# A change to a kernel

A Trainium2 kernel in raw Bass. Each change is traced through the code before it is run; then its result is given, and at the end why.

## The inputs

From the reference program:

~~~python
D_MODEL = 2048
BATCH = 1
SEQ = 256
DEPTH = 2
PLE_DIM = 256
D_FF = 4 * D_MODEL
NORM_EPS = 1e-6
ROPE_THETA = 500000.0
ROPE_FRACTION = 4
QBLK = 128
A_WIDTH = D_MODEL // 2
A_DV = 128
A_HEADS = A_WIDTH // A_DV
A_DC = A_DV // 2
A_IN = 3 * A_WIDTH
DIFF_SUBLN_EPS = 1e-5
B_WIDTH = D_MODEL // 2
B_HEAD = 64
B_HEADS = B_WIDTH // B_HEAD
DECAY_LORA = max(32, int(round(1.8 * D_MODEL ** 0.5 / 32)) * 32)
AAA_LORA = max(32, int(round(1.8 * D_MODEL ** 0.5 / 32)) * 32)
GATE_LORA = max(32, int(round(0.6 * D_MODEL ** 0.8 / 32)) * 32)
B_IN = 3 * B_WIDTH + DECAY_LORA + AAA_LORA + GATE_LORA
LNX_EPS = 64e-5
AB_IN = A_IN + B_IN
C_HEADS = 16
C_HEAD_DIM = D_MODEL // C_HEADS
C_KV_HEADS = 4
C_REP = C_HEADS // C_KV_HEADS
C_WIDTH = C_HEADS * C_HEAD_DIM
IDX_HEADS = 16
IDX_DIM = 64
TOPK_MAX = 256
LN_EPS = 1e-6
C_IN = C_WIDTH + 2 * C_KV_HEADS * C_HEAD_DIM + IDX_HEADS * IDX_DIM + IDX_DIM + IDX_HEADS
kernel_name = 'hybrid_diffattn_rwkv7_dsa_block'
~~~

The reference program's inputs, by name, type and shape:

~~~text
x: float32 [1, 256, 2048]
p: float32 [2, 1, 256, 256]
positions: int32 [1, 256]
mix_pre_g: float32 [2, 2048]
mix_post_g: float32 [2, 2048]
mlp_pre_g: float32 [2, 2048]
mlp_post_g: float32 [2, 2048]
w_mlp_up: float32 [2, 2048, 8192]
w_mlp_down: float32 [2, 8192, 2048]
w_ple_proj: float32 [2, 256, 2048]
w_ple_gate: float32 [2, 2048, 2048]
ple_post_g: float32 [2, 2048]
ab_w_in: float32 [1, 2048, 6592]
ab_w_out: float32 [1, 2048, 2048]
diff_lq1: float32 [1, 64]
diff_lk1: float32 [1, 64]
diff_lq2: float32 [1, 64]
diff_lk2: float32 [1, 64]
diff_subln_g: float32 [1, 128]
rwkv_mu: float32 [1, 3520]
rwkv_w0: float32 [1, 1024]
rwkv_w2: float32 [1, 96, 1024]
rwkv_a0: float32 [1, 1024]
rwkv_a2: float32 [1, 96, 1024]
rwkv_g2: float32 [1, 256, 1024]
rwkv_k_k: float32 [1, 1024]
rwkv_k_a: float32 [1, 1024]
rwkv_r_k: float32 [1, 16, 64]
rwkv_lnx_g: float32 [1, 1024]
rwkv_lnx_b: float32 [1, 1024]
c_w_in: float32 [1, 2048, 4176]
c_w_out: float32 [1, 2048, 2048]
idx_k_g: float32 [1, 64]
idx_k_b: float32 [1, 64]
~~~

## The kernel

This version passes the check below. Parts that the changes do not touch are left out, as marked.

~~~python
from contextlib import ExitStack, contextmanager
import math
import numpy as np
import concourse.bass as bass
from concourse import mybir
F32 = mybir.dt.float32
F32R = mybir.dt.float32r
BF16 = mybir.dt.bfloat16
I32 = mybir.dt.int32
ALU = mybir.AluOpType
ACT = mybir.ActivationFunctionType
AX = mybir.AxisListType
P = 128
T = 256
TT = T // P
D = 2048
KT = D // P
# ... lines 18 to 26 left out
C_HEADS, C_KV, C_HD = 16, 4, 128
IDX_H, IDX_D = 16, 64
C_IN = C_HEADS * C_HD + 2 * C_KV * C_HD + IDX_H * IDX_D + IDX_D + IDX_H
# ... lines 30 to 33 left out
CH = 64
NEG = -1e30
TAKEN = -3e38
W = 512
# ... lines 38 to 40 left out
def plan_slabs(plan):
    base, s = {}, 0
    for st in plan:
# ... lines 44 to 51 left out
        self.eng, self.sem, self.n, self.extra = eng, sem, 0, 0
# ... lines 53 to 63 left out
def build(nc, A, plan=FULL):
    base = plan_slabs(plan)
    ctx = ExitStack()
    sems = {}
    def sem(name):
        if name not in sems:
            sems[name] = ctx.enter_context(nc.semaphore(name))
        return sems[name]
# ... lines 72 to 78 left out
    psum = ctx.enter_context(nc.psum_tensor("psum", [P, 8 * 512], F32))
    bank = [psum[:, i * 512:(i + 1) * 512] for i in range(8)]
    h = at("h", [P, TT, D], F32, 0)
    uTh = at("uTh", [P, KT, T], F32R, 16)
    uTl = at("uTl", [P, KT, T], F32R, 32)
# ... lines 84 to 86 left out
    ident = at("ident", [P, P], F32, 112)
# ... lines 88 to 200 left out
    counts = {"m_sq": lambda st: 0 if st.endswith("_in") else 8,
# ... lines 202 to 208 left out
              "ev_ab_in": lambda st: 0, "ev_c_in": lambda st: 0,
              "h_sq": lambda st: 8 if st in GAIN else 0, "rstd": lambda st: 1 if st in GAIN else 0}
    for kind in ("xT", "xT_hi", "xT_lo"):
# ... lines 212 to 220 left out
    def mark(kind, st, v):
        before = order[:order.index(st)] if st in order else order
        return sem(kind), sum(counts[kind](a) for a in before) + v
    landed = [sem(f"landed{q}") for q in range(4)]
    hi_ready, lo_ready = sem("hi_ready"), sem("lo_ready")
    mm_used = sem("mm_used")
    def load_slab(sp, s, w, col, n, first=False):
        for q in range(4):
            if not first:
                sp.wait_ge(mm_used, 4 * s - 3 + q)
            sp.dma_start(raw[:, q, :, 0:n], w[q][:, :, bass.ds(col, n)]).then_inc(landed[q], 16)
    def split_hi(act, s, q, n=W):
        act.wait_ge(landed[q], 16 * (s + 1))
        act.activation(whi[:, q, :, 0:n], raw[:, q, :, 0:n], ACT.Copy).then_inc(hi_ready, 1)
    def split_lo(dve, s, q, n=W):
# ... lines 236 to 243 stand in the diff
                xl = lhs[1][:, 4 * q + k, tt * P:(tt + 1) * P]
                hi, lo = whi[:, q, k, 0:n], wlo[:, q, k, 0:n]
                pe.matmul(o, xh, hi, start=(q == 0 and k == 0), stop=False)
                pe.matmul(o, xh, lo, start=False, stop=False)
                last = pe.matmul(o, xl, hi, start=False, stop=(q == 3 and k == 3))
        return last
    def mm_slab(pe, s, par_, n=W, free=None, before=None, lhs=(uTh, uTl)):
        if free:
            pe.wait_ge(*free)
        for q in range(4):
            if before:
                before(q)
            pe.wait_ge(lo_ready, 4 * s + q + 1)
            mm_chunk(pe, q, par_, n, range(TT), lhs).then_inc(mm_used, 1)
    def mm_last_slab(pe, s, par_, free, before=None, lhs=(uTh, uTl)):
        pe.wait_ge(*free)
        for q in range(2):
            pe.wait_ge(lo_ready, 4 * s + q + 1)
            mm_chunk(pe, q, par_, W, range(TT), lhs).then_inc(mm_used, 1)
        if before:
            before()
        pe.wait_ge(lo_ready, 4 * s + 4)
        mm_chunk(pe, 2, par_, W, (0,), lhs)
        mm_chunk(pe, 3, par_, W, (0,), lhs).then_inc(sem("tile_mm"), 1)
        for q in (2, 3):
            mm_chunk(pe, q, par_, W, (1,), lhs).then_inc(mm_used, 1)
    def T_pe(pe, st, src, ready, b):
        for pr in range(2):
            g = 2 * b + pr
            if g >= 4:
                pe.wait_ge(*mark("xT_lo", st, g - 3))
            if g == 3 and st == order[0]:
                pe.wait_ge(sem("gpre_ready"), 1)
            for kk in range(2):
                for tt in range(TT):
                    if pr == 0 and kk == 0:
                        pe.wait_ge(*ready(tt, b))
# ... lines 281 to 283 left out
            last.then_inc(sem("xT"), 1)
    def T_act(act, st, b, gain=None):
        for pr in range(2):
            g = 2 * b + pr
            act.wait_ge(*mark("xT", st, g + 1))
# ... lines 289 to 292 left out
            last.then_inc(sem("xT_hi"), 1)
    def T_dve(dve, st, b, gain=None):
        for pr in range(2):
            g = 2 * b + pr
            dve.wait_ge(*mark("xT_hi", st, g + 1))
            for kk in range(2):
                k = 2 * g + kk
                x = bank[4 + g % 4][:, kk * T:(kk + 1) * T]
                if gain is None:
                    last = dve.tensor_tensor(uTl[:, k, :], x, uTh[:, k, :].bitcast(F32), ALU.subtract)
                else:
                    last = dve.scalar_tensor_tensor(out=uTl[:, k, :], in0=x, scalar=gpre[:, gain, k:k + 1],
                                                    in1=uTh[:, k, :].bitcast(F32), op0=ALU.mult,
                                                    op1=ALU.subtract)
            last.then_inc(sem("xT_lo"), 1)
    def pe_first(pe, st, s, par_, src, ready, n=W, free=None):
        T_pe(pe, st, src, ready, 0)
        def before(q):
            for b in (q + 1,) if q < 3 else ():
                T_pe(pe, st, src, ready, b)
            pe.wait_ge(*mark("xT_lo", st, 2 * q + 2))
        mm_slab(pe, s, par_, n, free, before)
    def act_first(act, st, s, n, gain, squares=None):
        first = st == order[0]
        for b in range(4):
            if not first and b == 0:
                split_hi(act, s, 2, n)
            T_act(act, st, b, gain)
            if first:
                split_hi(act, s, b, n)
            if squares and b:
                squares(b - 1)
            if not first and b == 1:
                split_hi(act, s, 3, n)
        if squares:
            squares(3)
    GROUPS = ((0, 0), (0, 1), (1, 0), (1, 1), (0, 2), (1, 2), (0, 3), (1, 3))
    def G_pe(pe, st, g):
        tt, b = GROUPS[g]
        if g >= 4:
            pe.wait_ge(*mark("xT_lo", st, g - 3))
# ... lines 334 to 336 left out
        last.then_inc(sem("xT"), 1)
    def G_out(eng, st, g, gain, high):
        tt, b = GROUPS[g]
        eng.wait_ge(*mark("xT" if high else "xT_hi", st, g + 1))
# ... lines 341 to 357 left out
        last.then_inc(sem("xT_hi" if high else "xT_lo"), 1)
    def pe_tiled_first(pe, st, s, par_, n, free):
        lhs = (uTh, uTl)
        def chunk(q, tiles, groups):
            pe.wait_ge(lo_ready, 4 * s + q + 1)
            pe.wait_ge(*mark("xT_lo", st, groups))
# ... lines 364 to 380 left out
        chunk(0, (1,), 3).then_inc(mm_used, 1)
        G_pe(pe, st, 4)
        G_pe(pe, st, 5)
        chunk(1, (1,), 4).then_inc(mm_used, 1)
# ... lines 385 to 388 left out
        chunk(2, range(TT), 6).then_inc(mm_used, 1)
        chunk(3, range(TT), 8).then_inc(mm_used, 1)
# ... lines 391 to 449 left out
    def tail_act(act, st, tt, early=True):
        s = base[st] + {"mlp": 31, "ple": 3}.get(st[:3], 3)
        x, mb = bank[2 * (s % 2) + tt][:], m[:, tt, 3 * W:4 * W]
# ... lines 453 to 463 left out
        if not early or tt == 0:
            if kept:
                act.activation(mb, x, ACT.Copy).then_inc(sem("m_out" if tt else "tile_out"), 1)
# ... lines 467 to 474 left out
    def tail_dve(dve, st, tt):
# ... lines 476 to 478 left out
        if st.startswith("mlp"):
            s = base[st] + 31
            dve.wait_ge(*((mm_used, 4 * s + 4) if tt else mark("tile_mm", st, 1)))
# ... lines 482 to 519 left out
    def square(act, x, total, signal, i, prev=None):
# ... lines 521 to 524 left out
        return act.activation(junk[:], x, ACT.Square, accum_out=total).then_inc(signal, 1)
# ... lines 526 to 552 left out
    def h_gain_pool(pool, st, prev):
        pool.wait_ge(*mark("gpost", prev, 16))
        for b in range(3):
# ... lines 556 to 558 left out
            for tt in range(TT):
                mb = m[:, tt, b * W:(b + 1) * W]
                pool.tensor_tensor(mb, mb, gpost[:, b * W:(b + 1) * W], ALU.mult).then_inc(sem("m_gained"), 1)
# ... lines 562 to 570 left out
    def free_of(st, i):
        if i >= 2:
            return mark(read_out[st][0], st, read_out[st][1] * (i - 1))
        if prv[st] is None:
            return None
        name, by, v = read_out[prv[st]]
        return mark(name, prv[st], by * (v + i))
# ... lines 578 to 580 left out
    def pool_setup(pool):
# ... lines 582 to 590 left out
        keep(ident[:], [[-1, P]], 1, 0, ALU.not_equal, 1.0).then_inc(sem("consts"), 1)
# ... lines 592 to 603 left out
        pool.tensor_tensor(c_id[:], *both(ident[:]), ALU.add).then_inc(sem("consts"), 1)
# ... lines 605 to 625 left out
    def act_setup(act):
        act.wait_ge(sem("gpre_T"), 1)
        act.activation(gpre[:], bank[7][:, 0:4 * KT], ACT.Copy).then_inc(sem("gpre_ready"), 1)
# ... lines 629 to 631 left out
    def step(fn, eng, s, st, nn, done, n=None, mid=None, skip=False, tail=False):
# ... lines 633 to 666 left out
    def mlp_pe(pe, l, Q):
        st = f"mlp{l}"
        s = base[st] + 8 * Q
        par_ = lambda r: (base[st] + r) % 2
# ... lines 671 to 694 left out
    def mlp_act(act, l, Q):
        st = f"mlp{l}"
        first = isinstance(Q, int) and Q == 0
        final = isinstance(Q, int) and Q == 3
        for r in range(8):
            s, j, par_ = base[st] + 8 * Q + r, r % 4, (base[st] + r) % 2
            def relu():
                act.wait_ge(mm_used, 4 * s + 4)
# ... lines 703 to 718 left out
    def mlp_dve(dve, l, Q):
        st = f"mlp{l}"
        first = isinstance(Q, int) and Q == 0
        final = isinstance(Q, int) and Q == 3
        for r in range(8):
            s, j, par_ = base[st] + 8 * Q + r, r % 4, (base[st] + r) % 2
# ... lines 725 to 730 left out
            def add():
                dve.wait_ge(mm_used, 4 * s + 4)
# ... lines 733 to 746 left out
    def ple_high(act, st, k):
        if k < 2:
            act.wait_ge(*mark("ple_in", st, 32))
            act.activation(wple_hi[:, k, 0:3 * W], wple[:, k, 0:3 * W], ACT.Copy).then_inc(sem("ple_hi"), 1)
        else:
            act.wait_ge(*mark("pT_mm", st, 1))
            act.activation(pTh[:].rearrange("p k t -> p (k t)"), bank[7][:], ACT.Copy).then_inc(sem("ple_hi"), 1)
# ... lines 754 to 763 left out
        before = 2 * ((s - 1) % 2)
# ... lines 765 to 774 left out
        for tt, b in enumerate(emb_banks(j, s)):
# ... lines 776 to 784 left out
        for tt, b in enumerate(emb_banks(j, s)):
            last = act.activation(emb[:, tt, j * W:(j + 1) * W], bank[b][:], ACT.Copy)
        last.then_inc(sem("emb_out"), 1)
    def w3_high(act, st):
        act.wait_ge(*mark("ple_in", st, 48))
        for k in range(2):
            act.activation(w3_hi[k][:], w3[:, k, :], ACT.Copy).then_inc(sem("ple_hi"), 1)
# ... lines 792 to 809 left out
        for tt in range(TT):
# ... lines 811 to 813 left out
        st = f"ple{l}"
# ... lines 815 to 824 left out
    def ple_act(act, l):
        st = f"ple{l}"
        act_tiled_first(act, st, base[st], W, None)
        for j in range(4):
            s = base[st] + j
            def sigmoid():
                act.wait_ge(mm_used, 4 * s + 4)
# ... lines 832 to 839 left out
        st = f"ple{l}"
# ... lines 841 to 852 left out
    def out_keep_act(act, st, j, done):
        s = base[st] + j
        act.wait_ge(mm_used, done)
        if j == 0:
            act.wait_ge(*mark("xT", st, 8))
        for tt in range(TT):
            square(act, bank[2 * (s % 2) + tt][:], ssq[:, tt, j:j + 1], *mark("m_sq", st, 2 * j + tt + 1))
        for tt in range(TT):
            last = act.activation(m[:, tt, j * W:(j + 1) * W], bank[2 * (s % 2) + tt][:], ACT.Copy)
        last.then_inc(sem("m_out"), 1)
    def out_act(act, st):
        s = base[st]
        if st == "ab_out":
# ... lines 866 to 869 left out
            split_hi(act, s, 2)
            split_hi(act, s, 3)
            T_act(act, st, 2)
            T_act(act, st, 3)
            split_hi(act, s + 1, 0)
            split_hi(act, s + 1, 1)
            split_hi(act, s + 1, 2)
            split_hi(act, s + 1, 3)
            out_keep_act(act, st, 0, 4 * s + 6)
# ... lines 879 to 886 stand in the diff
                 mid=(lambda: ple_high(act, nxt[st], 0)) if j == 2 else None)
            if j == 2:
                ple_high(act, nxt[st], 1)
                ple_high(act, nxt[st], 2)
    def out_dve(dve, link, st):
        s = base[st]
        if st == "ab_out":
            out_norm_dve(dve, link, 0, 4)
            T_dve(dve, st, 0)
            out_norm_dve(dve, link, 1, 0)
            out_norm_dve(dve, link, 1, 1)
            T_dve(dve, st, 1)
# ... lines 899 to 901 left out
            split_lo(dve, s, 2)
            out_norm_dve(dve, link, 1, 4)
            out_norm_dve(dve, link, 1, 5)
            split_lo(dve, s, 3)
            T_dve(dve, st, 2)
            T_dve(dve, st, 3)
            for q in range(4):
# ... lines 909 to 919 stand in the diff
            if j == 2:
                ple_low(dve, nxt[st], 1)
                ple_low(dve, nxt[st], 2)
    def out_pair_pe(pe, st, src, ready):
        T_pe(pe, st, src, ready, 0)
        for v in range(2):
            for q in range(4):
                j, kc = OUT_CHUNKS[v][q]
                s = base[st] + j
                if v == 0 and q == 0:
                    T_pe(pe, st, src, ready, 1)
                if v == 0 and q == 2:
                    pe.wait_ge(sem("y_out"), 2)
                if v == 0 and q == 3:
                    T_pe(pe, st, src, ready, 2)
                    T_pe(pe, st, src, ready, 3)
                pe.wait_ge(*mark("xT_lo", st, 2 * kc + 2))
                pe.wait_ge(lo_ready, 4 * (base[st] + v) + q + 1)
                for k in range(4):
                    for tt in range(TT):
                        o = bank[2 * (s % 2) + tt][:]
                        xh = uTh[:, 4 * kc + k, tt * P:(tt + 1) * P]
                        xl = uTl[:, 4 * kc + k, tt * P:(tt + 1) * P]
                        hi, lo = whi[:, q, k, :], wlo[:, q, k, :]
                        pe.matmul(o, xh, hi, start=(kc == 0 and k == 0), stop=False)
                        pe.matmul(o, xh, lo, start=False, stop=False)
                        last = pe.matmul(o, xl, hi, start=False, stop=(kc == 3 and k == 3))
                last.then_inc(mm_used, 1)
    def out_pe(pe, st, src, ready):
        if st == "ab_out":
# ... lines 950 to 960 stand in the diff
        for w in first_waits:
            pe.wait_ge(*w)
        for g, items in enumerate(groups):
            if g >= len(banks):
                o = g - len(banks)
                pe.wait_ge(sem(f"{name}_out{o % 2}"), o // 2 + 1)
            for i, x in enumerate(items):
                rows = x.shape[1]
                last = pe.transpose(bank[banks[g % len(banks)]][0:rows, i * P:(i + 1) * P], x, ident[:])
            last.then_inc(sem(f"{name}_tr"), 1)
    def tr_out(eng, name, outs, banks, me):
        for g, (o, rows, c0, c1) in enumerate(outs):
            if g % 2 == me:
                eng.wait_ge(sem(f"{name}_tr"), g + 1)
                x = bank[banks[g % len(banks)]][0:rows, c0:c1]
                ins = eng.activation(o, x, ACT.Copy) if me == 0 else eng.tensor_copy(o, x)
# ... lines 977 to 990 left out
        for tt in range(TT):
# ... lines 992 to 1025 left out
        st, b = "ab_in", base["ab_in"]
# ... lines 1027 to 1046 left out
    def ab_in_act(act):
        st, b = "ab_in", base["ab_in"]
        act_first(act, st, b, W, GAIN[st], x_squares(act, st))
        for i, (dst, col, n) in enumerate(ab_slabs):
# ... lines 1051 to 1069 left out
            act.wait_ge(mm_used, 4 * s + 4)
# ... lines 1071 to 1076 left out
            if i == 1:
                trig_act(act)
                act.wait_ge(sem("lam_sums"), 1)
                act.activation(lam[:, 0:2], lam[:, 0:2], ACT.Exp).then_inc(sem("lam_exp"), 1)
# ... lines 1081 to 1094 left out
    def ab_in_pool(pool):
# ... lines 1096 to 1099 left out
        pool.wait_ge(*mark("xT", "ab_in", 8))
# ... lines 1101 to 1104 left out
        for i, (_, col, n) in enumerate(ab_slabs[R0:]):
# ... lines 1106 to 1114 left out
            if i == LAST:
                pool.wait_ge(mm_used, 4 * (base["ab_in"] + N_AB))
# ... lines 1117 to 1123 left out
        done, before = sem(f"shifted{slot}"), shift_at(i)[0]
# ... lines 1125 to 1132 left out
    def kk_pool(pool):
# ... lines 1134 to 1137 left out
        pool.tensor_tensor(kk0, kv.rearrange("p t (f c) -> p t f c", f=2),
                           p_kk[:].rearrange("p (f c) -> p f c", f=2).unsqueeze(1).broadcast_to([P, TT, 2, W]),
                           ALU.mult).then_inc(sem("kk"), 1)
        pool.wait_ge(sem("kk"), 1)
        pool.memset(loraT[LW:LW + 1, 0:2, :], 1.0).then_inc(sem("ones"), 1)
        pool.wait_ge(sem("ones"), 1)
        for tt in range(TT):
            if tt:
                pool.wait_ge(sem("kk_sum"), 1)
            pool.tensor_tensor(kk_sq[:].rearrange("p (f c) -> p f c", f=2), kk0[:, tt], kk0[:, tt],
                               ALU.mult).then_inc(sem("kk"), 1)
    def kk_sum_dve(dve, tt):
        dve.wait_ge(sem("kk"), 2 + tt)
# ... lines 1151 to 1157 left out
    def kk_norm_pool(pool):
        pool.wait_ge(sem("kk_norm"), 1)
        for tt in range(TT):
            for f in range(2):
                x = kk0[:, tt, f].rearrange("p (h c) -> p h c", c=BH)
                pool.tensor_tensor(x, x, nrm[:, tt, 8 * f:8 * f + 8].unsqueeze(2).broadcast_to([P, 8, BH]),
                                   ALU.mult).then_inc(sem("kk"), 1)
    def lora_weights_pool(pool):
        for dst, w, b in ((w2, "rwkv_w2", "rwkv_w0"), (a2, "rwkv_a2", "rwkv_a0")):
            pool.dma_start(dst[0:LW, :], A[w][0]).then_inc(sem("lora_in"), 16)
            pool.dma_start(dst[LW:LW + 1, :], A[b][0].unsqueeze(0)).then_inc(sem("lora_in"), 16)
        pool.dma_start(g2[:], A["rwkv_g2"][0].rearrange("(k p) n -> p k n", p=P)).then_inc(sem("g2_in"), 16)
    def lora_params_pool(pool):
        pool.wait_ge(mm_used, 4 * (base["ab_in"] + N_AB) - 3)
# ... lines 1172 to 1180 left out
        before, mu_ = shift_at(i)
# ... lines 1182 to 1195 left out
        last = rope(dve, link, x, tt, 0, HALF_A, rt)
# ... lines 1197 to 1201 left out
        st, b = "ab_in", base["ab_in"]
# ... lines 1203 to 1259 left out
    def head_transposes_act(act, hd):
        act.wait_ge(sem("qk_tr"), hd + 1)
        act.activation(qkT[:], bank[4], ACT.Copy).then_inc(sem("qkT"), 1)
# ... lines 1263 to 1267 left out
        for tt, cols, _ in PARTS3:
# ... lines 1269 to 1282 left out
        for tt, cols, _ in PARTS3:
# ... lines 1284 to 1286 left out
    def head_exp_act(act, hd):
# ... lines 1288 to 1290 left out
        for tt, cols, _ in PARTS3:
            for c in range(2):
                i = 2 * tt + c
                act.activation(pe_[:, c, cols], sm[:, c, cols], ACT.Exp, bias=mx[:, 1, i:i + 1],
                               accum_out=mx[:, 2, i:i + 1]).then_inc(sem("a_exp"), 1)
# ... lines 1296 to 1302 left out
        for tt, cols, _ in PARTS3:
# ... lines 1304 to 1319 left out
    def head_weights_act(act, hd):
        act.wait_ge(sem("a_wT_tr"), hd + 1)
        act.activation(atT[:], bank[7][:, 0:3 * P], ACT.Copy).then_inc(sem("a_wT"), 1)
    def head_values_pe(pe, hd):
        pe.wait_ge(sem("a_wT"), hd + 1)
        for tt, _, n in PARTS3:
# ... lines 1326 to 1329 left out
    def head_out_act(act, hd):
        act.wait_ge(sem("a_pv"), hd + 1)
        act.activation(za[:, :, hd * P:(hd + 1) * P], bank[5][:, 0:T], ACT.Copy).then_inc(sem("a_y"), 1)
# ... lines 1333 to 1344 left out
        for tt in range(TT):
# ... lines 1346 to 1359 left out
    def lora_out_act(act, tt):
# ... lines 1361 to 1364 left out
        act.activation(loraT[:, 2:4, t], b2[:, 2:4, :], ACT.Copy).then_inc(sem("lora_T"), 1)
# ... lines 1366 to 1374 left out
        for tt in range(TT):
# ... lines 1376 to 1380 left out
        for tt in range(TT):
# ... lines 1382 to 1404 left out
    blocks = lambda b: pair_of(b).rearrange("p (i c) -> p i c", c=CH)
# ... lines 1406 to 1416 left out
    def rwkv_pool(pool):
        pool.wait_ge(mm_used, 4 * (base["ab_in"] + N_AB))
        pool.dma_start(lnx_g[:], A["rwkv_lnx_g"][0].partition_broadcast(P)).then_inc(sem("lnx_in"), 16)
        pool.dma_start(lnx_b[:], A["rwkv_lnx_b"][0].partition_broadcast(P)).then_inc(sem("lnx_in"), 16)
        for tt in range(TT):
# ... lines 1422 to 1519 left out
        tt, h_ = c // 2, c % 2
# ... lines 1521 to 1530 left out
        tt, h_ = c // 2, c % 2
# ... lines 1532 to 1539 left out
        tt, h_ = c // 2, c % 2
# ... lines 1541 to 1558 left out
        tt, h_ = c // 2, c % 2
# ... lines 1560 to 1650 left out
    def rwkv_act(act):
# ... lines 1652 to 1654 left out
        act.activation(ex1[0][:], sums(4), ACT.Exp, scale=dec).then_inc(sem("ex"), 1)
        act.activation(ex2[0][:], sums(4), ACT.Exp, scale=-dec).then_inc(sem("ex"), 1)
        act.wait_ge(sem("cum"), 2)
        act.activation(ex1[1][:], sums(6), ACT.Exp, scale=dec).then_inc(sem("ex"), 1)
        act.wait_ge(sem("cum"), 3)
        act.activation(ex3[0][:], sums(0), ACT.Exp, scale=dec).then_inc(sem("ex"), 1)
        act.activation(ex2[1][:], sums(6), ACT.Exp, scale=-dec).then_inc(sem("ex"), 1)
        act.wait_ge(sem("cum"), 4)
        act.activation(ex3[1][:], sums(2), ACT.Exp, scale=dec).then_inc(sem("ex"), 1)
# ... lines 1664 to 1685 left out
    def x_out_of(act, tt):
        for g in range(8):
            act.wait_ge(sem("x_tr"), 8 * tt + g + 1)
            act.activation(x_outs[tt][g].rearrange("p k t -> p (k t)"), bank[XB[tt][g % len(XB[tt])]],
                           ACT.Copy).then_inc(sem("x_out"), 1)
    def gate_out(act, tt, hf, b):
        act.wait_ge(sem("rw_gm"), 2 * tt + hf + 1)
        act.activation(gv[tt][:, hf * 512:hf * 512 + 512], bank[b], ACT.Copy).then_inc(sem("rw_g"), 1)
# ... lines 1694 to 1700 left out
    def x_out_act(act, c):
        act.wait_ge(sem("x_mm"), c + 1)
        for s_ in range(2 if c == 3 else 1):
            act.activation(Xs[half(c % 2), 512 * s_:512 * s_ + 512], bank[X_BANK[c // 2] + s_][half(c % 2), :],
                           ACT.Copy).then_inc(sem(f"x_out{s_}"), 1)
    def u_out_act(act, c):
        for s_ in range(2 if c == 3 else 1):
            act.wait_ge(sem("u_mm"), 2 * c + 1 + s_)
            act.activation(Us[half(c % 2), 512 * s_:512 * s_ + 512], bank[X_BANK[c // 2] + s_][half(c % 2), :],
                           ACT.Copy).then_inc(sem(f"u_out{s_}"), 1)
    def y_out_act(act, tt):
        act.wait_ge(sem("y_mm"), tt + 1)
        act.activation(zb[:, tt, 0:BW].rearrange("p (a s c) -> p s a c", s=2, c=CH),
                       pair_of(Y_BANK).rearrange("p (s a c) -> p s a c", s=2, c=CH), ACT.Copy).then_inc(sem("y_out"), 1)
    a4 = lambda x: x[:].rearrange("p t (f c) -> p t f c", f=2)
    def rwkv_early_dve(dve, link):
        dve.wait_ge(sem("rw_sig"), 4)
        dve.wait_ge(sem("ka_rk_in"), 32)
        dve.wait_ge(sem("kk"), 7)
# ... lines 1720 to 1723 left out
    def rwkv_dve(dve, link):
        for tt in range(TT):
# ... lines 1726 to 1759 left out
        dve.tensor_reduce(bon[:], heads4(rkr[:]), AX.X, ALU.add).then_inc(sem("bon"), 1)
# ... lines 1761 to 1820 left out
    def st_dve(dve, c):
        dve.wait_ge(sem("s_mm"), c + 1)
        dve.tensor_tensor(ST[:, c % 2], bank[S_BANK[c]].rearrange("p (a c) -> p a c", c=CH),
                          WL[:, :, c:c + 1].broadcast_to([P, 8, CH]), ALU.mult).then_inc(sem("st_upd"), 1)
# ... lines 1825 to 1848 left out
    C1, C2 = C_HEADS * C_HD, C_HEADS * C_HD + C_KV * C_HD
    C3 = C2 + C_KV * C_HD
    C4 = C3 + IDX_H * IDX_D
    C5 = C4 + IDX_D
    zc = at("zc", [P, TT, C_IN], F32, 120)
    qTc = at("qTc", [P, C_HEADS, T], F32, 153)
    kTc = at("kTc", [P, C_KV, T], F32, 169)
# ... lines 1856 to 1858 left out
    mb = at("mb", [P, TT, T], F32, 184)
    rl_ = at("rl_", [P, 2, 2, T], F32, 186)
    smc = at("smc", [P, 2, 2, T], F32, 190)
    pc = at("pc", [P, 2, 2, T], F32, 194)
    pcT = at("pcT", [P, 2, 4, P], F32, 198)
    kid = at("kid", [P, TT, P], F32, 202)
    rtc = at("rtc", [P, 4, 256], F32, 203)
    mxc = at("mxc", [P, 2, 8], F32, 152.625)
    rlc = at("rlc", [P, 4, 2], F32, 152.75)
    m8 = at("m8", [P, 8], F32, 152.8125)
    ikg = at("ikg", [P, 2, IDX_D], F32, 190)
    wis = at("wis", [P, TT, IDX_H], F32, 190.5)
    ki2 = at("ki2", [P, TT, IDX_D], F32, 191)
    lns = at("lns", [P, 4], F32, 191.5)
    c_slabs = [(C3 + j * C_W, C_W) for j in range(3)] + [(C1, W)] + [(j * W, W) for j in range(4)] + [(C2, W)]
    N_C = len(c_slabs)
    T_LN, T_QI, T_UNITS, T_TOPK = 13, 18, 20, 28
# ... lines 1876 to 1881 stand in the diff
            for g in range(4):
                for j, hp in enumerate((2 * g, 2 * g + 1)):
                    for tt in range(TT):
                        last = pe.transpose(bank[4 + g][:, (2 * j + tt) * P:(2 * j + tt + 1) * P],
                                            zc[:, tt, C3 + hp * P:C3 + (hp + 1) * P], ident[:])
                last.then_inc(sem("qi_tr"), 1)
        if t == T_QI + 1:
            pe.wait_ge(sem("qi_out"), 1)
            for tt in range(TT):
                last = pe.transpose(bank[4][:, tt * P:(tt + 1) * P], kid[:, tt, :], ident[:])
            last.then_inc(sem("qi_tr"), 1)
        if T_UNITS <= t < T_UNITS + nu // 2:
            for i in (2 * (t - T_UNITS), 2 * (t - T_UNITS) + 1):
                tt, hp = c_units[i]
                nk = (tt + 1) * P
# ... lines 1897 to 1899 left out
                    pe.wait_ge(sem("i_relu"), i - 1)
                for j in range(2):
                    r = slice(64 * j, 64 * j + 64)
                    last = pe.matmul(bank[4 + 2 * (i % 2) + j][:, 0:nk], qiT[r, hp, tt * P:(tt + 1) * P], kiT[r, 0:nk],
                                     start=True, stop=True)
# ... lines 1905 to 1910 stand in the diff
                if n >= 2:
                    pe.wait_ge(sem("qc_out"), 2 * n - 2)
                col = c_slabs[i][0]
                for g in range(2):
                    for j in range(2):
                        for tt in range(TT):
                            c = col + (2 * g + j) * P
                            last = pe.transpose(bank[b + g][:, (2 * j + tt) * P:(2 * j + tt + 1) * P],
                                                zc[:, tt, c:c + P], ident[:])
                    last.then_inc(sem("qc_tr"), 1)
    def c_side_act(act, t):
        if t == T_QI:
            for g in range(4):
                act.wait_ge(sem("qi_tr"), g + 1)
                act.activation(qiT[:, 2 * g:2 * g + 2, :], bank[4 + g], ACT.Copy).then_inc(sem("qi_out"), 1)
        if t == T_QI + 1:
            act.wait_ge(sem("qi_tr"), 5)
            act.activation(kiT[:], bank[4][:, 0:T], ACT.Copy).then_inc(sem("qi_out"), 1)
        if T_UNITS <= t < T_UNITS + nu // 2:
            for i in (2 * (t - T_UNITS), 2 * (t - T_UNITS) + 1):
                tt, hp = c_units[i]
                nk = (tt + 1) * P
# ... lines 1933 to 1936 left out
                x = psum[:, b0:b0 + 1024].rearrange("p (c k) -> p c k", c=2)[:, :, 0:nk]
                act.activation(rl_[:, i % 2, :, 0:nk], x, ACT.Relu).then_inc(sem("i_relu"), 1)
        for n, (i, _, t_tr, b) in enumerate(qk_blocks):
            if t == t_tr:
                for g in range(2):
                    act.wait_ge(sem("qc_tr"), 2 * n + g + 1)
                    o = kTc[:, 2 * g:2 * g + 2, :] if n == 0 else qTc[:, 4 * (n - 1) + 2 * g:4 * (n - 1) + 2 * g + 2, :]
                    act.activation(o, bank[b + g], ACT.Copy).then_inc(sem("qc_out"), 1)
    def c_side_dve(dve, link, t):
# ... lines 1946 to 1948 left out
        if t == T_LN:
            dve.wait_ge(sem("ev_c_in"), 3)
# ... lines 1951 to 1974 left out
        for n, (i, t_rope, _, _) in enumerate(qk_blocks):
            if t == t_rope:
                dve.wait_ge(sem("ev_c_in"), i + 1)
# ... lines 1978 to 1988 left out
        if T_UNITS <= t < T_UNITS + nu // 2:
            for i in (2 * (t - T_UNITS), 2 * (t - T_UNITS) + 1):
                tt, hp = c_units[i]
                nk = (tt + 1) * P
                dve.wait_ge(sem("i_relu"), i + 1)
                for j in range(2):
                    w_, sc, y = wis[:, tt, 2 * hp + j:2 * hp + j + 1], score[:, tt, 0:nk], rl_[:, i % 2, j, 0:nk]
                    if hp + j == 0:
# ... lines 1997 to 2001 left out
        if t - T_TOPK in range(4 * TT):
            tt, part = (t - T_TOPK) // 4, (t - T_TOPK) % 4
            nk = (tt + 1) * P
            sc, ca = score[:, tt, 0:nk], causal[:, T - nk:T]
            if part == 0:
                link(dve.tensor_tensor(sc, sc, ca, ALU.add))
            for _ in range(TOPK // 32):
                link(dve.max(m8[:], sc))
                link(dve.match_replace(sc, m8[:], sc, TAKEN))
# ... lines 2011 to 2016 stand in the diff
        for i in range(1, N_C):
            mm_slab(pe, b + i, (b + i) % 2, c_slabs[i][1], (sem("ev_c_in"), i - 1) if i > 1 else free_of(st, 1),
                    lambda q: c_side_pe(pe, 4 * i + q))
    def c_in_side(fn, side, eng, st, keep):
        b = base[st]
        for i in range(N_C):
# ... lines 2023 to 2027 left out
            for q in (0, 1):
                fn(eng, s + 1, q, c_slabs[i + 1][1] if i + 1 < N_C else W)
                if q == 1 and keep:
                    keep(i)
                if i:
                    side(4 * i + q + 3)
    def c_in_act(act):
        st, b = "c_in", base["c_in"]
        act_tiled_first(act, st, b, c_slabs[0][1], GAIN[st])
# ... lines 2037 to 2042 stand in the diff
                last = act.activation(zc[:, tt, col:col + n], bank[2 * ((b + i) % 2) + tt][:, 0:n], ACT.Copy,
                                      scale=rstd_h[:, tt:tt + 1])
            last.then_inc(sem("ev_c_in"), 1)
        c_in_side(split_hi, lambda t: c_side_act(act, t), act, st, keep)
    def c_in_dve(dve, link):
        st, b = "c_in", base["c_in"]
        dve_tiled_first(dve, link, st, b, c_slabs[0][1], GAIN[st])
        dve.wait_ge(sem("trig"), 2)
        c_in_side(split_lo, lambda t: c_side_dve(dve, link, t), dve, st, None)
    def c_pool(pool):
# ... lines 2053 to 2151 stand in the diff
                              y[:, tt, b * W:(b + 1) * W])
    def y_ready(st):
        if st == "ab_out":
            return lambda tt, b: (sem("ya_done"), tt + 1) if b < 2 else (sem("yb_done"), 2 * tt + b - 1)
        return lambda tt, b: (sem("c_y"), nu)
    mats = {"ab_in": A["ab_w_in"][0], "ab_out": A["ab_w_out"][0], "c_in": A["c_w_in"][0], "c_out": A["c_w_out"][0]}
# ... lines 2158 to 2160 left out
    def _(sp):
# ... lines 2162 to 2164 left out
        for st in order:
            b = base[st]
# ... lines 2167 to 2196 left out
            else:
# ... lines 2198 to 2201 left out
                for j in range(4):
                    if st == "ab_out" and j < 2:
                        for q in range(4):
                            jj, kc = OUT_CHUNKS[j][q]
                            sp.wait_ge(mm_used, 4 * (b + j) - 3 + q)
# ... lines 2207 to 2215 left out
        for tt in range(TT):
# ... lines 2217 to 2222 left out
    def _(pool):
        pool_setup(pool)
        for st in order:
# ... lines 2226 to 2232 left out
            if not st.endswith("_in"):
                g = {"ab_out": A["mix_post_g"][0], "c_out": A["mix_post_g"][1], "mlp0": A["mlp_post_g"][0],
                     "mlp1": A["mlp_post_g"][1], "ple0": A["ple_post_g"][0], "ple1": A["ple_post_g"][1]}[st]
                pool.wait_ge(*mark("xT_lo", st, 8))
# ... lines 2237 to 2251 left out
        for st in order:
# ... lines 2253 to 2269 left out
        for tt in range(TT):
# ... lines 2271 to 2277 left out
        for st in order:
# ... lines 2279 to 2296 left out
        for tt in range(TT):
# ... lines 2298 to 2303 left out
    def _(pe):
        pe.wait_ge(sem("consts"), 1)
        pe.wait_ge(sem("gpre_in"), 32)
        pe.transpose(bank[7][:, 0:4 * KT], g_rows[:], ident[0:4 * KT, 0:4 * KT]).then_inc(sem("gpre_T"), 1)
        for st in order:
# ... lines 2309 to 2336 left out
~~~

## The check

Each version is built for the chip and then run in the instruction-level simulator with its race detector on. The run must end, and the outputs must be finite and agree with the reference within bounds. A version can fail by a data race, a semaphore race, a deadlock, NaN or inf, wrong values, a read of memory that it has not written, or a refusal by the build. The simulator fills memory that was never written with NaN and refuses most reads of bytes that still belong to an earlier tile.

## Change 1, to the kernel above

~~~diff
--- before.py
+++ after.py
@@ -236,8 +236,8 @@
         dve.wait_ge(hi_ready, 4 * s + q + 1)
         dve.tensor_tensor(wlo[:, q, :, 0:n], raw[:, q, :, 0:n], whi[:, q, :, 0:n].bitcast(F32),
                           ALU.subtract).then_inc(lo_ready, 1)
-    def mm_chunk(pe, q, par_, n, tiles, lhs):
-        for k in range(4):
+    def mm_chunk(pe, q, par_, n, tiles, lhs, blocks=range(4)):
+        for k in blocks:
             for tt in tiles:
                 o = bank[2 * par_ + tt][:, 0:n]
                 xh = lhs[0][:, 4 * q + k, tt * P:(tt + 1) * P]
@@ -879,8 +879,6 @@
             split_hi(act, s + 2, 0)
             split_hi(act, s + 2, 1)
             out_keep_act(act, st, 1, 4 * s + 8)
-        else:
-            act_first(act, st, s, W, None)
         for j in range(2 if st == "ab_out" else 0, 4):
             step(split_hi, act, s + j, st, W if j < 3 else next_width(st),
                  lambda: out_keep_act(act, st, j, 4 * (s + j) + 4), skip=(j == 0), tail=(j == 3),
@@ -909,11 +907,6 @@
                 split_lo(dve, s + 1, q)
             split_lo(dve, s + 2, 0)
             split_lo(dve, s + 2, 1)
-        else:
-            for b in range(4):
-                T_dve(dve, st, b)
-                if b >= 2:
-                    split_lo(dve, s, b)
         for j in range(2 if st == "ab_out" else 0, 4):
             step(split_lo, dve, s + j, st, W if j < 3 else next_width(st), None, skip=(j == 0), tail=(j == 3),
                  mid=(lambda: ple_low(dve, nxt[st], 0)) if j == 2 else None)
@@ -950,11 +943,9 @@
             out_pair_pe(pe, st, src, ready)
         for j in range(2 if st == "ab_out" else 0, 4):
             s = base[st] + j
-            if j == 0:
-                pe_first(pe, st, s, s % 2, src, ready, W, free_of(st, 0))
-            elif j < 3:
+            if 0 < j < 3:
                 mm_slab(pe, s, s % 2, W, free_of(st, j), lambda q: pin_pe(pe, nxt[st]) if j == 2 and q == 3 else None)
-            else:
+            elif j == 3:
                 mm_last_slab(pe, s, s % 2, free_of(st, j))
     QB = (4, 5, 6, 7)
     def tr_pe(pe, name, groups, banks, first_waits=()):
@@ -1876,6 +1867,8 @@
     qk_blocks = [(3, 17, 29, 4), (4, 21, 30, 6), (5, 25, 32, 4), (6, 29, 33, 6), (7, 33, 35, 4)]
     c_units = [(tt, hp) for tt in range(TT) for hp in range(8)]
     nu = len(c_units)
+    a_units = [(tt, 2 * b + p_) for b in range(4) for tt in range(TT) for p_ in range(2)]
+    SC_BANK, PT_BANK, PV_BANK, ZT_BANK = (6, 7), (4, 5), 2, (3, 3, 3, 3, 3, 3, 4, 5)
     def c_side_pe(pe, t):
         if t == T_QI:
             pe.wait_ge(sem("qi_roped"), 1)
@@ -1905,6 +1898,10 @@
                 last.then_inc(sem("i_mm"), 1)
         for n, (i, _, t_tr, b) in enumerate(qk_blocks):
             if t == t_tr:
+                if n == 4:
+                    pe.wait_ge(sem("qc_out"), 2 * n)
+                    c_scores_pe(pe, 0)
+                    c_scores_pe(pe, 1)
                 pe.wait_ge(sem("qc_roped"), n + 1)
                 if n == 0:
                     pe.wait_ge(sem("i_relu"), nu)
@@ -2011,6 +2008,9 @@
             if part == 3:
                 link(dve.tensor_scalar(mb[:, tt, 0:nk], sc, TAKEN / 2, NEG, ALU.is_gt, ALU.mult))
                 link(dve.tensor_tensor(mb[:, tt, 0:nk], mb[:, tt, 0:nk], ca, ALU.add))
+                if tt == 1:
+                    c_mask_dve(dve, 0)
+                    c_mask_dve(dve, 1)
     def c_in_pe(pe):
         st, b = "c_in", base["c_in"]
         pe_tiled_first(pe, st, b, b % 2, c_slabs[0][1], free_of(st, 0))
@@ -2037,6 +2037,9 @@
         def keep(i):
             if i == 0:
                 act.wait_ge(*mark("rstd", st, 1))
+            if i == N_C - 1:
+                c_exp_act(act, 0)
+                c_exp_act(act, 1)
             act.wait_ge(mm_used, 4 * (b + i) + 4)
             col, n = c_slabs[i]
             for tt in range(TT):
@@ -2053,99 +2056,171 @@
         pool.wait_ge(sem("ev_c_in"), 1)
         for i, n in enumerate(("idx_k_g", "idx_k_b")):
             pool.dma_start(ikg[:, i, :], A[n][0].partition_broadcast(P)).then_inc(sem("ikg_in"), 16)
+    def unit(u):
+        tt, hp = a_units[u]
+        return tt, hp, (tt + 1) * P
+    def c_scores_pe(pe, u):
+        tt, hp, nk = unit(u)
+        if u >= 2:
+            pe.wait_ge(sem("c_masked"), u - 1)
+        for j in range(2):
+            last = pe.matmul(bank[SC_BANK[u % 2]][:, j * nk:(j + 1) * nk], qTc[:, 2 * hp + j, tt * P:(tt + 1) * P],
+                             kTc[:, hp // 2, 0:nk], start=True, stop=True)
+        last.then_inc(sem("c_scores"), 1)
+    def c_weights_pe(pe, u):
+        tt, hp, nk = unit(u)
+        pe.wait_ge(sem("c_exp"), 2 * u + 2)
+        if u >= 2:
+            pe.wait_ge(sem("c_wT"), u - 1)
+        for j in range(2):
+            for kb in range(tt + 1):
+                q = j * (tt + 1) + kb
+                last = pe.transpose(bank[PT_BANK[u % 2]][:, q * P:(q + 1) * P], pc[:, u % 2, j, kb * P:(kb + 1) * P],
+                                    ident[:])
+        last.then_inc(sem("c_tr"), 1)
+    def c_values_pe(pe, u):
+        tt, hp, nk = unit(u)
+        pe.wait_ge(sem("c_wT"), u + 1)
+        if u >= 1:
+            pe.wait_ge(sem("c_y"), u)
+        for j in range(2):
+            c = j * P
+            for kb in range(tt + 1):
+                last = pe.matmul(bank[PV_BANK][:, c:c + P], pcT[:, u % 2, j * (tt + 1) + kb, :],
+                                 zc[:, kb, C2 + (hp // 2) * P:C2 + (hp // 2 + 1) * P],
+                                 start=(kb == 0), stop=(kb == tt))
+        last.then_inc(sem("c_pv"), 1)
+    def c_turn_pe(pe, g):
+        st = "c_out"
+        pe.wait_ge(sem("c_y"), 4 * (g // 2) + 4)
+        if 0 < g < 6:
+            pe.wait_ge(*mark("xT_lo", st, g))
+        if g == 6:
+            pe.wait_ge(sem("c_wT"), nu)
+        for kk in range(2):
+            for tt in range(TT):
+                c = (2 * g + kk) * P
+                last = pe.transpose(bank[ZT_BANK[g]][:, (2 * kk + tt) * P:(2 * kk + tt + 1) * P], zc[:, tt, c:c + P],
+                                    ident[:])
+        last.then_inc(sem("xT"), 1)
+    def c_turn_high(act, g):
+        st = "c_out"
+        act.wait_ge(*mark("xT", st, g + 1))
+        act.activation(uTh[:, 2 * g:2 * g + 2, :], bank[ZT_BANK[g]].rearrange("p (k t) -> p k t", k=2),
+                       ACT.Copy).then_inc(sem("xT_hi"), 1)
+    def c_turn_low(dve, g):
+        st = "c_out"
+        dve.wait_ge(*mark("xT_hi", st, g + 1))
+        dve.tensor_tensor(uTl[:, 2 * g:2 * g + 2, :], bank[ZT_BANK[g]].rearrange("p (k t) -> p k t", k=2),
+                          uTh[:, 2 * g:2 * g + 2, :].bitcast(F32), ALU.subtract).then_inc(sem("xT_lo"), 1)
+    def c_out_blocks(pe, q, blocks):
+        st, s = "c_out", base["c_out"]
+        if q == 0 and blocks[0] == 0:
+            pe.wait_ge(*free_of(st, 0))
+        if blocks[0] == 0:
+            pe.wait_ge(lo_ready, 4 * s + q + 1)
+            pe.wait_ge(*mark("xT_lo", st, 2 * q + 2))
+        last = mm_chunk(pe, q, s % 2, W, range(TT), (uTh, uTl), blocks)
+        if blocks[-1] == 3:
+            last.then_inc(mm_used, 1)
+    TURNS = {8: 0, 9: 1, 12: 2, 13: 3, 16: 4, 17: 5}
     def c_pe(pe):
         pe.wait_ge(sem("qc_out"), 2 * len(qk_blocks))
-        pe.wait_ge(sem("ev_c_in"), N_C)
-        for i in range(nu + 3):
+        for i in range(2, nu + 3):
             if i < nu:
-                tt, hp = c_units[i]
-                nk = (tt + 1) * P
-                if i >= 2:
-                    pe.wait_ge(sem("c_masked"), i - 1)
-                for j in range(2):
-                    last = pe.matmul(bank[2 * (i % 2) + j][:, 0:nk], qTc[:, 2 * hp + j, tt * P:(tt + 1) * P],
-                                     kTc[:, hp // 2, 0:nk], start=True, stop=True)
-                last.then_inc(sem("c_scores"), 1)
-            if 0 <= i - 2 < nu:
-                u = i - 2
-                tt, hp = c_units[u]
-                pe.wait_ge(sem("c_exp"), 2 * u + 2)
-                if u >= 2:
-                    pe.wait_ge(sem("c_wT"), u - 1)
-                for j in range(2):
-                    for kb in range(tt + 1):
-                        q = j * (tt + 1) + kb
-                        last = pe.transpose(bank[4 + u % 2][:, q * P:(q + 1) * P], pc[:, u % 2, j, kb * P:(kb + 1) * P],
-                                            ident[:])
-                last.then_inc(sem("c_tr"), 1)
+                c_scores_pe(pe, i)
+            if i == 2:
+                c_weights_pe(pe, 0)
+                pe.wait_ge(sem("ev_c_in"), N_C)
+            if 1 <= i - 2 < nu:
+                c_weights_pe(pe, i - 2)
+            if 0 <= i - 3 < nu:
+                c_values_pe(pe, i - 3)
+            if i in TURNS:
+                c_turn_pe(pe, TURNS[i])
+            if i >= 12 and i - 12 < 7:
+                c_out_blocks(pe, (i - 12) // 4, range((i - 12) % 4, (i - 12) % 4 + 1))
+        c_out_blocks(pe, 1, range(3, 4))
+        c_out_blocks(pe, 2, range(0, 2))
+        c_turn_pe(pe, 6)
+        c_turn_pe(pe, 7)
+        c_out_blocks(pe, 2, range(2, 4))
+        c_out_blocks(pe, 3, range(4))
+    def c_exp_act(act, i):
+        tt, hp, nk = unit(i)
+        act.wait_ge(sem("c_max"), i + 1)
+        if i >= 2:
+            act.wait_ge(sem("c_tr"), i - 1)
+        for j in range(2):
+            act.activation(pc[:, i % 2, j, 0:nk], smc[:, i % 2, j, 0:nk], ACT.Exp, bias=mxc[:, i % 2, 2 + j:3 + j],
+                           accum_out=mxc[:, i % 2, 4 + j:5 + j]).then_inc(sem("c_exp"), 1)
+    def c_act(act):
+        s = base["c_out"]
+        for i in range(2, nu + 3):
+            if i < nu:
+                c_exp_act(act, i)
             if 0 <= i - 3 < nu:
                 u = i - 3
-                tt, hp = c_units[u]
-                pe.wait_ge(sem("c_wT"), u + 1)
-                if u >= 2:
-                    pe.wait_ge(sem("c_y"), u - 1)
-                for j in range(2):
-                    for kb in range(tt + 1):
-                        last = pe.matmul(bank[6 + u % 2][:, j * P:(j + 1) * P], pcT[:, u % 2, j * (tt + 1) + kb, :],
-                                         zc[:, kb, C2 + (hp // 2) * P:C2 + (hp // 2 + 1) * P],
-                                         start=(kb == 0), stop=(kb == tt))
-                last.then_inc(sem("c_pv"), 1)
-    def c_act(act):
-        for i in range(nu + 3):
-            if i < nu:
-                tt, hp = c_units[i]
-                nk = (tt + 1) * P
-                act.wait_ge(sem("c_max"), i + 1)
-                if i >= 2:
-                    act.wait_ge(sem("c_tr"), i - 1)
-                for j in range(2):
-                    act.activation(pc[:, i % 2, j, 0:nk], smc[:, i % 2, j, 0:nk], ACT.Exp,
-                                   bias=mxc[:, i % 2, 2 + j:3 + j],
-                                   accum_out=mxc[:, i % 2, 4 + j:5 + j]).then_inc(sem("c_exp"), 1)
-            if 0 <= i - 3 < nu:
-                u = i - 3
-                tt, hp = c_units[u]
+                tt, hp, nk = unit(u)
                 act.wait_ge(sem("c_pv"), u + 1)
                 act.wait_ge(sem("c_rl"), u + 1)
                 for j in range(2):
-                    hd = 2 * hp + j
-                    last = act.activation(zc[:, tt, hd * P:(hd + 1) * P], bank[6 + u % 2][:, j * P:(j + 1) * P],
+                    hd, c = 2 * hp + j, j * P
+                    last = act.activation(zc[:, tt, hd * P:(hd + 1) * P], bank[PV_BANK][:, c:c + P],
                                           ACT.Copy, scale=rlc[:, u % 4, j:j + 1])
                 last.then_inc(sem("c_y"), 1)
+            if i - 1 in TURNS:
+                c_turn_high(act, TURNS[i - 1])
+            if i in (11, 15):
+                split_hi(act, s, {11: 2, 15: 3}[i])
+        c_turn_high(act, 6)
+        c_turn_high(act, 7)
+    def c_mask_dve(dve, i):
+        tt, hp, nk = unit(i)
+        dve.wait_ge(sem("c_scores"), i + 1)
+        if i >= 2:
+            dve.wait_ge(sem("c_exp"), 2 * (i - 1))
+        x = bank[SC_BANK[i % 2]][:, 0:2 * nk].rearrange("p (c k) -> p c k", c=2)
+        y = smc[:, i % 2, :, 0:nk]
+        dve.scalar_tensor_tensor(out=y, in0=x, scalar=C_HD ** -0.5,
+                                 in1=mb[:, tt, 0:nk].unsqueeze(1).broadcast_to([P, 2, nk]), op0=ALU.mult,
+                                 op1=ALU.add).then_inc(sem("c_masked"), 1)
+        if i >= 2:
+            c_copy_dve(dve, i - 2)
+        dve.wait_ge(sem("c_masked"), i + 1)
+        dve.tensor_reduce(mxc[:, i % 2, 0:2], y, AX.X, ALU.max).then_inc(sem("c_top"), 1)
+        if i >= 2:
+            c_recip_dve(dve, i - 2)
+        dve.wait_ge(sem("c_top"), i + 1)
+        if i >= 2:
+            dve.wait_ge(sem("c_rl"), i - 1)
+        dve.tensor_scalar(mxc[:, i % 2, 2:4], mxc[:, i % 2, 0:2], -1.0, None, ALU.mult).then_inc(sem("c_max"), 1)
+    def c_copy_dve(dve, u):
+        nq = 2 * (a_units[u][0] + 1)
+        dve.wait_ge(sem("c_tr"), u + 1)
+        if u >= 2:
+            dve.wait_ge(sem("c_pv"), u - 1)
+        dve.tensor_copy(pcT[:, u % 2, 0:nq, :], bank[PT_BANK[u % 2]][:, 0:nq * P]).then_inc(sem("c_wT"), 1)
+    def c_recip_dve(dve, u):
+        dve.wait_ge(sem("c_exp"), 2 * u + 2)
+        if u >= 4:
+            dve.wait_ge(sem("c_y"), u - 3)
+        dve.reciprocal(rlc[:, u % 4, :], mxc[:, u % 2, 4:6]).then_inc(sem("c_rl"), 1)
     def c_dve(dve, link):
-        for i in range(nu + 2):
+        s = base["c_out"]
+        for i in range(2, nu + 3):
             if i < nu:
-                tt, hp = c_units[i]
-                nk = (tt + 1) * P
-                dve.wait_ge(sem("c_scores"), i + 1)
-                if i >= 2:
-                    dve.wait_ge(sem("c_exp"), 2 * (i - 1))
-                x = psum[:, 1024 * (i % 2):1024 * (i % 2) + 1024].rearrange("p (c k) -> p c k", c=2)[:, :, 0:nk]
-                y = smc[:, i % 2, :, 0:nk]
-                dve.scalar_tensor_tensor(out=y, in0=x, scalar=C_HD ** -0.5,
-                                         in1=mb[:, tt, 0:nk].unsqueeze(1).broadcast_to([P, 2, nk]), op0=ALU.mult,
-                                         op1=ALU.add).then_inc(sem("c_masked"), 1)
-            if i >= 2:
-                u = i - 2
-                nq = 2 * (c_units[u][0] + 1)
-                dve.wait_ge(sem("c_tr"), u + 1)
-                if u >= 2:
-                    dve.wait_ge(sem("c_pv"), u - 1)
-                dve.tensor_copy(pcT[:, u % 2, 0:nq, :], bank[4 + u % 2][:, 0:nq * P]).then_inc(sem("c_wT"), 1)
-            if i < nu:
-                dve.wait_ge(sem("c_masked"), i + 1)
-                dve.tensor_reduce(mxc[:, i % 2, 0:2], y, AX.X, ALU.max).then_inc(sem("c_top"), 1)
-            if i >= 2:
-                dve.wait_ge(sem("c_exp"), 2 * u + 2)
-                if u >= 4:
-                    dve.wait_ge(sem("c_y"), u - 3)
-                dve.reciprocal(rlc[:, u % 4, :], mxc[:, u % 2, 4:6]).then_inc(sem("c_rl"), 1)
-            if i < nu:
-                dve.wait_ge(sem("c_top"), i + 1)
-                if i >= 2:
-                    dve.wait_ge(sem("c_rl"), i - 1)
-                dve.tensor_scalar(mxc[:, i % 2, 2:4], mxc[:, i % 2, 0:2], -1.0, None,
-                                  ALU.mult).then_inc(sem("c_max"), 1)
+                c_mask_dve(dve, i)
+            elif i - 2 < nu:
+                c_copy_dve(dve, i - 2)
+                c_recip_dve(dve, i - 2)
+            if i - 2 in TURNS:
+                c_turn_low(dve, TURNS[i - 2])
+            if i in (12, 16):
+                split_lo(dve, s, {12: 2, 16: 3}[i])
+        c_turn_low(dve, 5)
+        c_turn_low(dve, 6)
+        c_turn_low(dve, 7)
     def y_src(st):
         y = za if st == "ab_out" else zc
         return lambda tt, b: (zb[:, tt, (b - 2) * W:(b - 1) * W] if st == "ab_out" and b >= 2 else
~~~

### Trace

1. Hunks in order.
 - `mm_chunk` gains `blocks=range(4)`.
 - `out_act`, `out_dve`, `out_pe` lose the c_out first-slab branch: `act_first`, `T_dve`, `split_lo` for chunks 2 and 3, `pe_first` with `free_of(st, 0)`.
 - `a_units` is new, with SC banks 6 and 7, PT banks 4 and 5, PV bank 2, and ZT bank 3 for turns 0..5, then 4 and 5.
 - `c_side_pe` issues scores 0 and 1 at t=35. `c_side_dve` masks both units after the last top-k part. `keep(N_C-1)` runs both exps.
 - `c_pe`, `c_act`, `c_dve` start at i=2 and interleave turns (`xT`, `xT_hi`, `xT_lo`), chunk splits of c_out slab 0, and its matmul blocks.

2. `mm_chunk` default: other callers keep k = 0..3. With blocks `range(0,1)` only q=0, k=0 has start=True, and q=3, k=3 has stop=True, so the flags stay those of one accumulation group. This closes.

3. Removed first-slab code. The splits of chunks 2 and 3 return in `c_act` (i = 11, 15) and `c_dve` (i = 12, 16), before `step` proceeds to later slabs, and the `lo_ready` order 0, 1, 2, 3 holds. `free_of(st, 0)` returns in `c_out_blocks` for q=0, block 0. Nothing is lost.

4. Early scores. At t=35, `pe.wait_ge(sem("qc_out"), 2 * n)` is 8, so block n=3 (banks 6 and 7) is evacuated. Units 0 and 1 are (tt 0, hp 0) and (tt 0, hp 1), which read qTc heads 0..3 (block n=1) and kTc (n=0), both written by then. Each bank takes 2*nk = 256 columns, and 512 for tt=1, exactly one bank. Two start=True matmuls share it, but the second clears bits and not data, as the Trainium skill's PSUM page says, and neither column range accumulates afterwards.

5. Could the early part hang? DVE at t=35 waits `c_scores` 1 and 2. PE issues them after `qc_out` 8, which ACT gives at t=33. `c_exp_act(0)` waits `c_max` 1, which DVE gives in the same side call. None of these needs the last `ev_c_in`. The i<2 units skip the reuse waits. smc at 190..194 covers wis, ki2 and lns, whose DVE uses come at t of 27 or less. This part goes through.

6. Banks in the main loop. Score u reuses bank 6+u%2 after `c_masked` u-1, meaning unit u-2 has been read. Bank 4+u%2 waits `c_wT` u-1. Bank 2 waits `c_y` u, and its first write follows `ev_c_in` 9. Turns 6 and 7 in banks 4 and 5 follow `c_wT` 16. Turn g transposes heads 2g and 2g+1, which are hp=g, finished by units up to 4*(g//2)+3, matching `c_y` 4*(g//2)+4. The base values of the slabs are set in omitted lines, so the parity that keeps c_out slab 0 off banks 2 and 3 is not settled here.

7. Pipeline without turns, at i=4. PE: scores 4 wait `c_masked` 3 (DVE trip 2); weights 2 wait `c_exp` 6 (ACT trip 2); values 1 wait `c_wT` 2 (DVE trip 3) and `c_y` 1 (ACT trip 3). DVE trip 4: `c_scores` 5 (PE trip 4), `c_exp` 6, `c_tr` 3 (PE trip 4), `c_pv` 1 (PE trip 3). ACT trip 4: `c_max` 5, `c_tr` 3, `c_pv` 2, `c_rl` 2. Every wait points to an earlier trip or an earlier place in the same one.

8. Now the turns. TURNS maps 8 to 0 and 9 to 1. PE trip 8 ends with `c_turn_pe(pe, 0)`, which waits `c_y` 4 (ACT trip 6) and increments `xT`. ACT runs `c_turn_high` under `i - 1 in TURNS`, so high 0 is in ACT trip 9, after `c_exp_act(act, 9)` (needs `c_max` 10, from DVE trip 9) and `c_y` of unit 6. It can run. DVE runs `c_turn_low` under `i - 2 in TURNS`, so low 0 is at the end of DVE trip 10.

9. PE trip 9 reaches `c_turn_pe(pe, 1)`: `if 0 < g < 6: pe.wait_ge(*mark("xT_lo", st, g))`, the stage's first `xT_lo`. Is another source available? Within c_out only `c_turn_low` increments `xT_lo`, and the first call is low 0. `mark` adds earlier stages' totals, so with counts matching the increments the earlier stages cannot supply it.

10. Can DVE trip 10 reach low 0 while PE stands there? Trip 10 first calls `c_mask_dve(dve, 10)`, whose first line is `dve.wait_ge(sem("c_scores"), i + 1)`, value 11. `c_scores` is raised once per unit: two at t=35, then units 2..9 in PE trips 2..9, total 10. The eleventh is `c_scores_pe(pe, 10)` at the start of PE trip 10, behind the turn-1 wait in PE program order. So PE waits for DVE's low 0, and DVE waits for PE's scores 10. This is a cycle.

11. Could ACT break it? ACT raises neither `c_scores` nor `xT_lo`; after trip 9 it stops at `c_max` 11, which also needs DVE trip 10. Nothing in the cycle depends on timing. The same cycle would recur at turn 3: PE trip 13 waits `xT_lo` 3, low 2 lies in DVE trip 14, and mask 14 wants `c_scores` 15 while 14 exist.

12. Remaining places: `c_turn_low(dve, 5)` after the loop agrees with i-2=17 falling outside range(2, 19). The final blocks wait `xT_lo` 6 and 8. The slab-1 matmuls into banks 2 and 3 come after `xT_lo` 8 and `c_y` 16. The operands are legal for their engines.

13. Weighing: the bank and buffer handovers traced are closed by waits, apart from the unseen base parity. The turn-1 wait at PE trip 9 against the DVE's score wait at trip 10 is a closed cycle on every schedule. The forecast is a hang inside the c attention loop.

Verdict before the run: it deadlocks (chance of passing: 4 in 100).

### Result

The version deadlocked.

~~~text
DeadlockException: Deadlock detected!
simulate(): machine quiescent with 21 timeline(s) still parked — deadlock:
  Core 0: DVE waits for PE, PE waits for DVE.
  The program has branches, so an instruction said to be still to come may never run.
  Core 0: DVE is stuck at I-5761 (EventSemaphore, just before kernel.py:2185): c_scores (Sem250) is 10 and must be >= 11. PE I-15240 (Matmult, kernel.py:2067) would add 1, but comes 5 instructions after I-15234, where PE is stuck; 5 more instructions would add to it.
  Core 0: PE is stuck at I-15234 (Matmult, kernel.py:2103): xT_lo (Sem151) is 40 and must be >= 41. DVE I-5775 (TensorTensor, kernel.py:2114) would add 1, but comes 9 instructions after I-5761, where DVE is stuck; 23 more instructions would add to it.
  Core 0: ACT is stuck at I-2858 (EventSemaphore, just before kernel.py:2155): c_max (Sem217) is 10 and must be >= 11. DVE I-5773 (TensorS
~~~

## Trying a fix

Step 10 found it. The message's PE stop at `xT_lo` 41 is turn 1 awaiting c_out's first low, evidently on a base of 40; DVE's `c_scores` 10 of 11 is mask 10. `c_turn_low` must precede `c_mask_dve`, which also mends turn 3 (step 11).

~~~diff
--- before.py
+++ after.py
@@ -2210,4 +2210,6 @@
         s = base["c_out"]
         for i in range(2, nu + 3):
+            if i - 2 in TURNS:
+                c_turn_low(dve, TURNS[i - 2])
             if i < nu:
                 c_mask_dve(dve, i)
@@ -2215,6 +2217,4 @@
                 c_copy_dve(dve, i - 2)
                 c_recip_dve(dve, i - 2)
-            if i - 2 in TURNS:
-                c_turn_low(dve, TURNS[i - 2])
             if i in (12, 16):
                 split_lo(dve, s, {12: 2, 16: 3}[i])
~~~

Low 0 now opens DVE trip 10 and needs only high 0 from ACT trip 9. That trip needs `c_max` 10, `c_tr` 8, `c_pv` 7 and `c_rl` 7, all raised before PE's turn-1 wait or in earlier DVE trips. Turns 3 and 5 follow the same way. Counts and buffers do not change. The remaining risk is the unseen base parity, on which slab 0's banks rest, and left-out loads timed by the turns. Chance of passing: 85 in 100.

The patched version passed the check.

The pass confirms that low 0 no longer sits behind mask 10, so the patch cures the cycle; the patched version was not run on a chip. The same move serves turn 3, and low 4, for which turn 5 waits, has no mask ahead of it in its trip in either version. On DVE trips 10, 11, 14 and 15 the mask now stands behind ACT's high turn of the trip before.

## Why change 1 failed

The deciding rule comes from the code and the message: each engine runs its own stream in order, and both missing increments lie behind the other engine's wait. Before the change all units ended before the turns, which waited for `c_y` at `nu`, so no score lay behind a turn. A chip would hang too: the Trainium skill's hang page names unsatisfiable semaphore waits as a cause (not run).

The trace in hindsight. The forecast was right. Step 10 decided it, on top of steps 8 and 9, and the message settles the doubt in step 9 about whether earlier stages could supply `xT_lo`. Step 11 on ACT is confirmed by the message; its further cycle at turn 3 recounts correctly but was not reached. Step 6 left the slab parity to omitted lines, and steps 3 and 5 lean on partly omitted code.

To carry over. When work with its own handshake is interleaved into a pipeline of several in-order queues, write out for each added wait the trip in which its increment is issued, and every wait ahead of that increment on the other engine, then check that none of those needs, directly or through a further engine, something behind the new wait.
